# A change to a kernel

A Trainium2 kernel in Tile for eight cores. Each change is traced through the code before it is run; then its result is given, and at the end why.

## The inputs

From the reference program:

~~~python
D_MODEL = 2048
BATCH = 1
SEQ = 256
DEPTH = 1
N_MIXERS = 2
N_A_LAYERS = (DEPTH + N_MIXERS - 1) // N_MIXERS
N_B_LAYERS = DEPTH // N_MIXERS
HGRN_EXPAND = 128
HGRN_HEADS = D_MODEL // HGRN_EXPAND
HGRN_KEY_DIM = HGRN_HEADS * HGRN_EXPAND
HGRN_HEAD_V = D_MODEL // HGRN_HEADS
CHUNK = 64
CONV_WIDTH = 3
FFN_DIM = 5632
EPS = 1e-6
kernel_name = "bidir_hgrn2_shortconv_convffn_hybrid"
_drawn_inputs = setup_float32
def setup_float32(seed: int = 0) -> dict:
    key = jax.random.key(0)
    ks = jax.random.split(key, 16)
    D, K, F = D_MODEL, HGRN_KEY_DIM, FFN_DIM
    nrm = lambda k, shape, scale: jax.random.normal(k, shape, jnp.float32) * scale
    return {
        "x": nrm(ks[0], (BATCH, SEQ, D), 1.0),
        "hgrn_w_in": nrm(ks[1], (N_A_LAYERS, D, 3 * K + 2 * D), D ** -0.5),
        "hgrn_w_out": nrm(ks[2], (N_A_LAYERS, D, D), D ** -0.5),
        "hgrn_gnorm": 1.0 + nrm(ks[3], (N_A_LAYERS, HGRN_HEAD_V), 0.02),
        "hgrn_lower_bounds": nrm(ks[4], (2, N_A_LAYERS, K), 1.0),
        "sconv_w_in": nrm(ks[5], (N_B_LAYERS, D, 3 * D), D ** -0.5),
        "sconv_w_conv": nrm(ks[6], (N_B_LAYERS, CONV_WIDTH, D), CONV_WIDTH ** -0.5),
        "sconv_w_out": nrm(ks[7], (N_B_LAYERS, D, D), D ** -0.5),
        "ffn_w_in": nrm(ks[8], (DEPTH, D, 2 * F), D ** -0.5),
        "ffn_w_conv": nrm(ks[9], (DEPTH, CONV_WIDTH, 2 * F), CONV_WIDTH ** -0.5),
        "ffn_w_out": nrm(ks[10], (DEPTH, F, D), F ** -0.5),
        "norm_pre_mix": 1.0 + nrm(ks[11], (DEPTH, D), 0.02),
        "norm_post_mix": 1.0 + nrm(ks[12], (DEPTH, D), 0.02),
        "norm_pre_ffn": 1.0 + nrm(ks[13], (DEPTH, D), 0.02),
        "norm_post_ffn": 1.0 + nrm(ks[14], (DEPTH, D), 0.02),
    }
def setup_float32(seed=0):
    import zlib
    import numpy as np
    out = dict(_drawn_inputs(seed))
    spreads = {}
    factors = {'hgrn_gnorm': 3.392, 'norm_post_mix': 3.532, 'norm_pre_ffn': 3.352, 'norm_post_ffn': 4.829}
    for name, (base, spread) in spreads.items():
        noise = np.random.default_rng([zlib.crc32(name.encode()), seed]).standard_normal(out[name].shape)
        drawn = base * np.exp(spread * noise) if base else spread * noise
        out[name] = __import__('jax').numpy.asarray(drawn.astype(out[name].dtype))
    for name, factor in factors.items():
        out[name] = (out[name] * factor).astype(out[name].dtype)
    return out
def setup_inputs():
    return {k: jnp.asarray(v).astype(jnp.bfloat16) for k, v in setup_float32(0).items()}
~~~

## The kernel

This version passes the check below. Parts that the changes do not touch are left out, as marked.

~~~python
import contextlib
import dataclasses
import ml_dtypes
import numpy as np
import concourse.bass as bass
import concourse.tile as tile
from concourse import mybir
BF = mybir.dt.bfloat16
F32 = mybir.dt.float32
AF = mybir.ActivationFunctionType
ALU = mybir.AluOpType
AX = mybir.AxisListType
GROUPS = [list(range(8))]
D = 2048
SEQ = 256
FFN = 5632
FL = FFN // 8
EPS = 1e-6
BIG = 1e19
HALVES = ((0, 129), (129, 127))
NJ = (65, 64)
LEVELS = ((0, 0), (1, 1), (2, 2), (3, 3), (5, 4), (6, 5), (7, 6))
NWARM = 7
HOLDS = ((17,), (18,), (19,))
def input_shard_spec():
    cores = ("core_a", "core_b", "hbm")
    return {
        "hgrn_w_out": (None, None, cores),
        "ffn_w_out": (None, None, cores),
        "norm_post_mix": (None, cores),
        "norm_post_ffn": (None, cores),
    }
def _segment_table():
    t = np.arange(128)
    out = np.zeros((128, 9, 128), np.float32)
    def fill(slot, h, parity):
        for col in range(128):
            blk = col // h
            lo, hi = blk * h, blk * h + h
            odd = (blk % 2) if parity is None else parity
            out[(t >= lo) & (t <= col) if odd else (t > col) & (t < hi), slot, col] = 1.0
# ... lines 42 to 44 left out
    fill(8, 128, 1)
    return out.reshape(128, -1).astype(ml_dtypes.bfloat16)
def _block_masks():
    m = np.zeros((128, 5, 32), np.float32)
# ... lines 49 to 62 left out
    block = (np.arange(128)[:, None] // 32 == np.arange(128)[None, :] // 32).astype(np.float32)
    return np.concatenate([m.reshape(128, -1), full, block], axis=1).astype(ml_dtypes.bfloat16)
def _parity_table():
    p = np.zeros((8, 128, 2), np.float32)
    for r in range(8):
        p[r, :, 0] = r % 2
        p[r, :, 1] = 1 - r % 2
    return p
def kernel(tc: tile.TileContext, ins: dict, outs: list) -> None:
    nc = tc.nc
# ... lines 73 to 82 left out
    f_cv = ins["ffn_w_conv"][0]
    mult, add = ALU.mult, ALU.add
    sync_edge = mybir.DependencyInfo(mybir.DependencyClass.Sync, mybir.DependencyReason.DATA)
    with (
        tc.tile_pool(name="const", bufs=1) as cst,
        tc.tile_pool(name="keep", bufs=1) as kp,
        tc.psum_pool(name="banks", bufs=1) as pp,
    ):
        turns = {}
        def bank(b, shape, dt, name):
            if not isinstance(b, int):
                turns[b] = turns.get(b, -1) + 1
                b = b[turns[b] % len(b)]
            return pp.tile(shape, dt, name=name, tag=f"bank{b}")
        ET = mybir.EngineType
        TR, DB, ZB, XB = (6, 7), (4, 5, 1), (3, 0, 4, 5, 1, 2), (6, 7, 4, 3, 5)
        ident = cst.tile([128, 128], BF, name="ident")
        rowsA = cst.tile([16, 128], BF, name="rowsA")
        rowsN = cst.tile([16, 128], BF, name="rowsN")
        rowsB = cst.tile([5, 128], BF, name="rowsB")
        rowsC = cst.tile([6, FL], BF, name="rowsC")
        segt = cst.tile([128, 2, 9, 128], BF, name="segt")
        mskt = cst.tile([128, 5 * 32 + 256], BF, name="mskt")
        nwb = cst.tile([128, 256], BF, name="nwb")
        par = cst.tile([128, 2], F32, name="par")
        epst = cst.tile([128, 1], F32, name="epst")
        mean1 = cst.tile([128, 1], BF, name="mean1")
        mean2 = cst.tile([128, 1], BF, name="mean2")
        onesb = cst.tile([128, 128], BF, name="onesb")
        onesf = cst.tile([128, 128], F32, name="onesf")
        zero = cst.tile([128, 512], BF, name="zero")
        colsA = cst.tile([128, 16], F32, name="colsA")
        colsN = cst.tile([128, 16], F32, name="colsN")
        colsB = cst.tile([128, 5], F32, name="colsB")
        w12 = cst.tile([128, 2], F32, name="w12")
        cols2 = cst.tile([128, 7, 6], F32, name="cols2")
        colsm = cst.tile([128, 3], F32, name="colsm")
        xT = kp.tile([128, 16, SEQ], BF, name="xT")
        xoT = kp.tile([128, 2, SEQ], BF, name="xoT")
        wO1 = kp.tile([128, 16, 256], BF, name="wO1")
        wFA = kp.tile([128, 16, 2, 384], BF, name="wFA")
        wFB = kp.tile([128, 16, 2, 320], BF, name="wFB")
        wFm = kp.tile([128, 16, 2, 64], BF, name="wFm")
        wG = kp.tile([128, 8, 5, 256], BF, name="wG")
        wG2 = kp.tile([128, 4, 256], BF, name="wG2")
        malls = [kp.tile([128, 2, 8, (T + 1) // 2 * 2], BF, name=f"mall{hf}") for hf, (_, T) in enumerate(HALVES)]
        stalls = [kp.tile([128, 8, 8], F32, name=f"stall{hf}") for hf in range(2)]
        msts = [kp.tile([128, 2, 4], F32, name=f"mst{hf}") for hf in range(2)]
        mms = [kp.tile([128, 2, (T + 1) // 2 * 2], BF, name=f"mm{hf}") for hf, (_, T) in enumerate(HALVES)]
        sps = [kp.tile([128, 2, 4, T], BF, name=f"sp{hf}") for hf, (_, T) in enumerate(HALVES)]
        yall = [kp.tile([128, 8, (130, 128)[i % 2]], BF, name=f"yall{i}") for i in range(4)]
        def rsqrt(dst, src, scale=1.0):
            nc.scalar.activation(dst, src, AF.Ln, scale=scale, bias=epst[0 : src.shape[0], :])
            return nc.scalar.activation(dst, dst, AF.Exp, scale=-0.5)
        xv = x2d.rearrange("(g p) d -> p g d", p=128)
        wv = w_in.rearrange("(c p) (s n) -> p c s n", p=128, s=5)
        def stat_mm(pst, hf, ct, ks, first):
            t0, T = HALVES[hf]
            nj = NJ[hf]
            for j in range(2):
                lo = 0 if j == 0 else T - nj
                for k in ks:
                    nc.tensor.matmul(pst[0:nj, j, k : k + 1], sps[hf][:, ct, k, lo : lo + nj], (mean2 if k == 1 else mean1)[:], start=first and j + k == 0, stop=ct == 1, skip_group_check=True)
        def ffw(c, j):
            if j < 10:
                w, k = (wFA, j % 5) if j % 5 < 3 else (wFB, j % 5 - 3)
                return w[:, c, j // 5, k * 128 : k * 128 + 128]
            return wFm[:, c].rearrange("p s n -> p (s n)")
        def pair(jj):
            return (jj, jj + 5) if jj < 5 else (10,)
        T0 = HALVES[0][1]
        pbs, bs = [], [kp.tile([128, 2, T0], F32, name="b0")]
        def input_term(k, cs):
            for c in cs:
                if c == 0:
                    pbs.append(bank(4, [128, 2, 136], F32, f"pb{k}"))
                for i, j in enumerate(pair(k)):
                    nc.tensor.matmul(pbs[k][:, i, 0:T0], ffw(c, j), xT[:, c, 0:T0], start=c + i == 0, stop=c == 15, skip_group_check=True)
            if c == 15:
                nc.scalar.copy(bs[k][:], pbs[k][:, :, 0:T0])
        with tc.tile_pool(name="stage1", bufs=1) as s1:
            E = [[s1.tile([128, 3, n, 256], BF, name=f"E{i}{p}") for p, n in enumerate((4, 5))] for i in range(2)]
            wA = s1.tile([128, 16, 2, 256], BF, name="wA")
            wB = s1.tile([128, 16, 256], BF, name="wB")
            wC = s1.tile([128, 16, 2, 256], BF, name="wC")
            wCf = wC[:].rearrange("p c s n -> p (c s n)").rearrange("p (a g n) -> p a g n", a=2, g=2)
            xr = [wCf[:, 0, g, :] for g in range(2)]
            def load_x(eng, lo, n):
                eng.dma_start(wCf[:, 0, :, lo * 256 : (lo + n) * 256], xv[:, :, lo * 256 : (lo + n) * 256])
            def load_w(dst, s, i):
                nc.sync.dma_start(dst, wv[:, 4 * i : 4 * i + 4, s, bass.ds(pid * 256, 256)])
# ... lines 174 to 186 left out
                    load_x(nc.sync, 6, 2)
            for i in range(4):
                load_w(wB[:, 4 * i : 4 * i + 4], 0, i)
                if i == 0:
                    nc.sync.dma_start(segt[:, 0], seg_c[:, :].rearrange("p (b c) -> p b c", b=9))
            nc.sync.dma_start(mskt[:], msk_c[:, :])
            def hold(i, ins):
                tc.add_manual_dep(wfd[i].ins, ins.ins.name, sync_edge, reason="exchange first")
            nc.gpsimd.memset(epst[:], EPS)
            for m in mms + msts:
                nc.gpsimd.memset(m[:], 0.0)
            nc.gpsimd.memset(mean1[:], 1.0 / D)
            nc.gpsimd.memset(mean2[:], 2.0 / D)
            nc.gpsimd.memset(onesb[:], 1.0)
            nc.gpsimd.memset(onesf[:], 1.0)
            pidg = nc.gpsimd.partition_id()
            nc.gpsimd.dma_start(rowsB[0:2, :], ins["norm_post_mix"][0].rearrange("(c p) -> c p", p=128))
            nc.gpsimd.dma_start(rowsB[2:4, :], ins["norm_pre_ffn"][0].rearrange("(c p) -> c p", p=128)[bass.ds(pidg * 2, 2), :])
            nc.gpsimd.dma_start(rowsB[4:5, :], ins["hgrn_gnorm"][:, :])
# ... lines 206 to 208 left out
            def pick(ap, h, odd):
                return ap.rearrange("p d (b two h) -> p d b two h", two=2, h=h)[:, :, :, odd, :]
            for slot, lvl in LEVELS + ((4, 7), (8, 7)):
                h = 1 << lvl
                for odd in range(2):
# ... lines 214 to 217 left out
                    else:
                        a, b, c = (pick(v, h, odd)[:, 0] for v in (segt[:, 1, slot : slot + 1], segt[:, 0, slot : slot + 1], ident[:].unsqueeze(1)))
                    nc.gpsimd.tensor_tensor(a, b, c, ALU.subtract if odd else add)
            xw0 = s1.tile([128, 16, SEQ], BF, name="xw0")
            ssqh = cst.tile([128, 2, 2], F32, name="ssqh")
            ssq0 = cst.tile([128, 2], F32, name="ssq0")
            r0 = cst.tile([128, 2], F32, name="r0")
            nr0 = cst.tile([128, 2], F32, name="nr0")
            wAf = wA[:].rearrange("p c s n -> p (c s n)")
            wBf = wB[:].rearrange("p c n -> p (c n)")
            L = wAf[:, 0:1024].rearrange("p (g n) -> p g n", g=2)
# ... lines 229 to 232 left out
            S = [s1.tile([128, 3, 256], BF, name=f"S{i}") for i in range(2)]
            dgr = s1.tile([128, 2, 128], BF, name="dgr")
            r0b = s1.tile([128, 256], F32, name="r0b")
            kd = s1.tile([128, 2, 256], BF, name="kd")
            AT = wBf[:, 1024:2048].rearrange("p (a b c) -> p a b c", a=2, b=2)
            spread = [s1.tile([128, 2, 4, 32], BF, name=f"spread{i}") for i in range(2)]
            comp = s1.tile([128, 2, 2, 32], BF, name="comp")
            sq = [s1.tile([128, 256], BF, name=f"sq{i}") for i in range(2)]
            rs = [scr[:, 2048 + 256 * i : 2304 + 256 * i] for i in range(2)]
            yt = [scr[:, 256 * i : 256 * i + 256] for i in range(2)]
            ysb = [s1.tile([128, SEQ], BF, name=f"ysb{i}") for i in range(2)]
            with tc.tile_pool(name="tmp", bufs=2) as tp:
                pw = bank(0, [128, 512], F32, "pw")
                for i in range(NWARM):
                    nc.tensor.matmul(pw[:], zero[:, 0:128], zero[:], start=True, stop=True)
                pf = [bank(1 + g, [128, 512], F32, f"pf{g}") for g in range(2)]
                def gates(cs):
                    for c in cs:
                        for g in range(2):
                            nc.tensor.matmul(pf[g][:], xw0[:, c, g * 128 : g * 128 + 128], wA[:, c].rearrange("p s n -> p (s n)"), start=c == 0, stop=c == 15)
                region = contextlib.ExitStack()
                region.enter_context(tc.manual_schedule(engines={ET.PE, ET.Activation, ET.DVE}))
                if True:
                    pts = []
                    def turn(k):
                        pt = bank(XB, [128, 2, 256], BF, "pt")
                        pts.append(pt)
                        for cc in range(2):
                            for g in range(2):
                                c = 2 * k + cc
                                nc.tensor.transpose(pt[:, cc, g * 128 : g * 128 + 128], xr[g][:, c * 128 : c * 128 + 128], ident[:])
                    def scaled_x(dst, cols, k):
                        for cc in range(2):
                            c = 2 * k + cc
                            nc.vector.tensor_scalar(dst[:, c, :], pts[k][:, cc, :], cols[:, c : c + 1], None, mult)
                    def columns(dst, rows, n):
                        p = bank(0, [128, 16], BF, "pr")
                        nc.tensor.transpose(p[:, 0:n], rows[:], ident[0:n, 0:n])
                        nc.vector.tensor_copy(dst[:], p[:, 0:n])
                    for h in range(2):
                        for g in range(2):
                            cs = slice(1024 * h, 1024 * h + 1024)
                            nc.scalar.activation(wCf[:, 1, g, cs], xr[g][:, cs], AF.Square, accum_out=ssqh[:, h, g : g + 1])
                    turn(0)
                    columns(colsA, rowsA, 16)
# ... lines 278 to 317 left out
                for i in range(16, len(wfd)):
                    tc.add_manual_dep(wfd[i].ins, wfd[i - (4 if i == 16 else 2 if i < 20 else 3)].ins.name, sync_edge, reason="short queue")
                es = {}
                def proj(dst, w, lo, hi):
                    for i in range(lo, hi):
                        c, hd = i // 2, i % 2
                        nc.tensor.matmul(dst[:, hd, :], w(c)[:, hd * 128 : hd * 128 + 128], xw0[:, c, :], start=i == 0, stop=c == 15, skip_group_check=True)
# ... lines 325 to 338 left out
                def scaled_v():
                    for hd, g, pv in vs_ready:
                        nc.scalar.mul(vs[:, g, hd * 128 : hd * 128 + 128], pv[:, g, :], r0[:, g : g + 1])
                    vs_ready.clear()
                left = [128]
                def fill(n, it=[]):
                    n = max(0, min(n, left[0]))
                    left[0] -= n
                    if not it:
                        it.append(work())
                    while n > 0:
                        n -= next(it[0])
                def silu_a(key, ps):
                    i = "qg".index(key)
                    zz, e = (scr[:, k : k + 512].rearrange("p (h n) -> p h n", h=2) for k in (512 * i, 2048 + 512 * i))
                    es[key] = zz, e
                    nc.vector.tensor_mul(zz, ps[:], r0b[:].unsqueeze(1).to_broadcast([128, 2, 256]))
                    if i:
                        fold(1, 1)
                    nc.scalar.activation(e, zz, AF.Exp, scale=-1.0)
                    nc.vector.tensor_scalar(e, e, BIG, 1.0, ALU.min, add)
                def silu_b(key):
                    nc.scalar.activation(es[key][1], es[key][1], AF.Ln)
                def silu_c(key):
                    nc.scalar.activation(es[key][1], es[key][1], AF.Exp, scale=-1.0)
                def Ev(hd, slot):
                    return E[hd][slot > 3][:, :, slot - 4 * (slot > 3), :]
                def decay(hd, i):
                    part, d, g = i // 4, i // 2 % 2, i % 2
                    lo, n = (4 + g, 4) if part else (1, 3)
                    pd = bank(DB, [128, 4, 128], F32, "pd")
                    nc.tensor.matmul(pd[:, 0:n], L[:, g, d * 256 + hd * 128 : d * 256 + hd * 128 + 128], segt[:, d, lo : lo + n, :], start=True, stop=True)
                    nc.scalar.activation(E[hd][part][:, 2 - 2 * d, lo - 4 * part : lo - 4 * part + n, g * 128 : g * 128 + 128], pd[:, 0:n], AF.Exp, scale=-1.0)
                def keys(hd):
                    pk = bank(TR, [128, 2, 256], BF, "pk")
                    for d in range(2):
                        for g in range(2):
                            nc.tensor.transpose(pk[:, 1 - d, g * 128 : g * 128 + 128], kr[:, g, d * 256 + hd * 128 : d * 256 + hd * 128 + 128], ident[:])
                    nc.vector.tensor_copy(S[hd][:, 0:3:2, :], pk[:])
                    nc.gpsimd.tensor_add(kd[:, hd, :], S[hd][:, 0, :], S[hd][:, 2, :])
                def queries(hd):
                    zz, e = es["q"]
                    nc.vector.tensor_mul(S[hd][:, 1, :], zz[:, hd], e[:, hd])
                def nearest(hd):
                    row = [128, 2, 256]
                    qb = S[hd][:, 1:2, :].to_broadcast(row)
                    v = Ev(hd, 0)
                    for odd in range(2):
                        nc.gpsimd.tensor_copy(pick(v[:, 1:2, :], 1, odd), pick(S[hd][:, 2 - 2 * odd : 3 - 2 * odd, :], 1, odd))
                    nc.vector.tensor_mul(v[:, 0:3:2, :], S[hd][:, 0:3:2, :], qb)
                    nc.vector.tensor_sub(v[:, 0:3:2, :], qb, v[:, 0:3:2, :])
                def fold(hd, part):
                    for slot, lvl in LEVELS[1:4] if part == 0 else LEVELS[4:]:
                        h = 1 << lvl
                        eng = nc.gpsimd if slot in (6, 7) else nc.vector
                        for odd in range(2):
                            o = slice(odd, odd + 2) if h < 32 else slice(0, 3, 2)
                            eng.tensor_mul(pick(Ev(hd, slot)[:, o, :], h, odd), pick(Ev(hd, slot)[:, 0:3:2, :], h, odd), pick(S[hd][:, 1 - odd : 3 - odd, :], h, odd))
                    if part:
                        for slot, odd in ((4, 0), (8, 1)):
                            c = odd * 128
                            nc.vector.tensor_mul(Ev(hd, slot)[:, 0:3:2, c : c + 128], Ev(hd, slot)[:, 0:3:2, c : c + 128], S[hd][:, 1 - odd : 3 - odd, c : c + 128])
# ... lines 401 to 413 left out
                def near_sum(hd, pc):
                    prod = tp.tile([128, 2, 5, 32], BF, name="prod", tag="prod")
                    nc.vector.tensor_mul(prod[:], pc[:], mskt[:, 0:160].rearrange("p (l t) -> p l t", t=32).unsqueeze(1).to_broadcast([128, 2, 5, 32]))
                    with nc.allow_low_precision("masked terms, one per row"):
                        nc.vector.tensor_reduce(comp[:, hd], prod[:].rearrange("p g l t -> p g t l"), AX.X, add)
                    nc.vector.tensor_mul(spread[hd][:], comp[:, hd].unsqueeze(2).to_broadcast([128, 2, 4, 32]), mskt[:, 288:416].rearrange("p (j t) -> p j t", j=4).unsqueeze(1).to_broadcast([128, 2, 4, 32]))
# ... lines 420 to 434 left out
                def far_copy(hd, pa):
                    nc.scalar.copy(AT[:, hd].rearrange("p a b -> p (a b)")[:, 128:384], pa[:].rearrange("p a b -> p (a b)")[:, 128:384])
                def far_sum(hd, pa):
                    paf = pa[:].rearrange("p a b -> p (a b)")
                    af = AT[:, hd].rearrange("p a b -> p (a b)")
                    ad = af.rearrange("p (a b) -> p a b", b=128)[:, 0:4:3, :]
                    pd_ = paf.rearrange("p (a b) -> p a b", b=128)[:, 0:4:3, :]
                    nc.vector.tensor_mul(ad, pd_, mskt[:, 160:288].unsqueeze(1).to_broadcast([128, 2, 128]))
                    nc.vector.tensor_add(ad, ad, spread[hd][:].rearrange("p g j t -> p g (j t)"))
                def heads_out(hd, sg):
                    nc.tensor.matmul(po[hd][:], vs[:, sg, hd * 128 : hd * 128 + 128], AT[:, hd, sg, :], start=sg == 0, stop=sg == 1, skip_group_check=True)
                def head_square(hd):
                    nc.scalar.activation(sq[hd][:], po[hd][:], AF.Square, scale=128**-0.5)
                def head_gate(hd):
                    nc.vector.scalar_tensor_tensor(yt[hd], po[hd][:], colsB[:, 4:5], Gt[:, hd, :], mult, mult)
                def head_mean(hd):
                    pn = bank(TR, [128, 256], F32, "pn")
                    nc.tensor.matmul(pn[:], onesb[:], sq[hd][:], start=True, stop=True)
                    rsqrt(rs[hd], pn[:])
                def send_y(hd):
                    for i, (lo, n) in enumerate(((0, 130), (128, 128))):
                        ya = yall[2 * hd + i][:]
                        y0 = 130 if i else 0
                        yi = nc.vector.tensor_mul(ysb[hd][:, y0 : lo + n], yt[hd][:, y0 : lo + n], rs[hd][:, y0 : lo + n])
                        for k in HOLDS[hd] if i else ():
                            hold(k, yi)
                        with tc.collective(replica_groups=GROUPS, shared_outs=[ya], sems=1, stream=f"y{hd}{i}") as cc:
                            inc = cc.remote_dma_broadcast_einops(ya, ysb[hd][:, lo : lo + n], remote_sem=cc.sems[0], repeat="R p t -> S p R t")
                            cc.wait_inc(cc.sems[0], inc, acquire=[ya])
                with region:
                    pq = bank(3, [128, 2, 256], F32, "pq")
# ... lines 466 to 470 left out
                    for g in range(2):
                        nc.scalar.activation(ev[g], pf[g][:], AF.Exp, scale=nr0[:, g : g + 1])
                        nc.vector.tensor_scalar(uv[g], ev[g], BIG, 1.0, ALU.min, add)
                    for g in range(2):
                        nc.scalar.activation(uv[g], uv[g], AF.Ln)
# ... lines 476 to 480 left out
                    for g in range(2):
# ... lines 482 to 484 left out
                        nc.vector.scalar_tensor_tensor(kr[:, g, :], ev[g], BIG, uv[g], ALU.min, mult)
                    wq = lambda c: wB[:, c, :]
                    pg = bank(0, [128, 2, 256], F32, "pg")
                    proj(pq, wq, 0, 12)
# ... lines 489 to 511 left out
                    for i in range(8):
                        fill(6 if i < 4 else 4)
                        decay(1, i)
                        if i == 3:
                            nearest(1)
                            fold(1, 0)
                    for hf, (t0, T) in enumerate(HALVES):
                        nc.gpsimd.tensor_mul(sps[hf][:, :, 3, :], xoT[:, :, t0 : t0 + T], xoT[:, :, t0 : t0 + T])
                    fill(64 - 128 + left[0])
                    pc0 = near(0)
# ... lines 522 to 557 left out
        with (
            tc.tile_pool(name="stage2", bufs=1) as s2,
            tc.tile_pool(name="tmp2", bufs=2) as tp,
        ):
            x1o = s2.tile([128, 2, SEQ], BF, name="x1o")
            z = s2.tile([128, 11, SEQ + 2], BF, name="z")
            acts, aalls = [], []
            for hf, (t0, T) in enumerate(HALVES):
                acts.append(s2.tile([128, 6, 128], BF, name=f"act{hf}"))
                aalls.append(s2.tile([128, 8, 6, 128], BF, name=f"aall{hf}"))
            if True:
                mws = [s2.tile([128, 2, T], BF, name=f"mw{hf}") for hf, (_, T) in enumerate(HALVES)]
                pms = [[bank(((1, 2), (3, 0))[hf][ct], [128, 136], F32, f"pm{hf}") for ct in range(2)] for hf in range(2)]
                def mview(hf):
                    return malls[hf][:, :, :, 0 : HALVES[hf][1]].rearrange("p h r t -> p r h t")
                def warm(n):
                    pw = bank(TR, [128, 512], F32, "pw")
                    for i in range(n):
                        nc.tensor.matmul(pw[:], zero[:, 0:128], zero[:], start=True, stop=True)
                def wout(head, hf, ct, rs=range(8)):
                    t0, T = HALVES[hf]
                    ya, lo = yall[2 * head + hf], hf
                    for r in rs:
                        nc.tensor.matmul(pms[hf][ct][:, 0:T], wO1[:, 2 * r + head, ct * 128 : ct * 128 + 128], ya[:, r, lo : lo + T], start=head + r == 0, stop=head == 1 and r == 7, skip_group_check=True)
                firsts = []
                def payload(hf, ct):
                    T = HALVES[hf][1]
                    msg = mms[hf][:, ct, 0:T]
                    if ct == 0:
                        firsts.append(nc.vector.tensor_scalar(msg, pms[hf][ct][:, 0:T], w12[:, ct : ct + 1], None, mult))
                    else:
                        late = nc.scalar.mul(msg, pms[hf][ct][:, 0:T], w12[:, ct : ct + 1])
                        tc.add_manual_dep(late.ins, firsts[hf].ins.name, sync_edge, reason="message order")
                def send_m(hf, ct, n):
                    mm, mall = mms[hf][:, ct : ct + n], malls[hf][:, ct : ct + n]
                    with tc.collective(replica_groups=GROUPS, shared_outs=[mall], sems=1, stream=f"m{hf}{ct}") as cc:
                        inc = cc.remote_dma_broadcast_einops(mall, mm, remote_sem=cc.sems[0], repeat="R p c t -> S p c R t")
                        cc.wait_inc(cc.sems[0], inc, acquire=[mall])
                def post(hf, between=lambda: None):
                    t0, T = HALVES[hf]
                    sp, mw = sps[hf], mws[hf]
                    for ct in (1, 0):
                        wp = colsB[:, ct : ct + 1]
                        if ct == 0:
                            nc.vector.tensor_scalar(mw[:, ct, :], pms[hf][ct][:, 0:T], wp, None, mult)
                        else:
                            nc.scalar.mul(mw[:, ct, :], pms[hf][ct][:, 0:T], wp)
                    def squares():
                        for ct in (1, 0):
                            nc.scalar.activation(sp[:, ct, 0, :], pms[hf][ct][:, 0:T], AF.Square)
                    if hf == 0:
                        squares()
                    for ct in range(2):
                        nc.vector.tensor_mul(sp[:, ct, 2, :], mw[:, ct, :], mw[:, ct, :])
                        nc.vector.tensor_mul(sp[:, ct, 1, :], mw[:, ct, :], xoT[:, ct, t0 : t0 + T])
                        if ct == 0:
                            between()
                            if hf:
                                squares()
                psts = {}
                def stats(hf):
                    psts[hf] = bank(TR, [128, 2, 4], F32, "pst")
                    for ct in range(2):
                        stat_mm(psts[hf], hf, ct, range(4), ct == 0)
                def share(hf):
                    nj = NJ[hf]
                    mst, pst = msts[hf], psts[hf]
                    nc.vector.tensor_copy(mst[0:nj], pst[0:nj])
                    with tc.collective(replica_groups=GROUPS, shared_outs=[stalls[hf][:]], sems=1, stream=f"s{hf}") as cc:
                        inc = cc.remote_dma_broadcast_einops(stalls[hf][:], mst[:].rearrange("p j k -> p (j k)"), remote_sem=cc.sems[0], repeat="R p t -> S p R t")
                        cc.wait_inc(cc.sems[0], inc, acquire=[stalls[hf][:]])
                h2s, r2s = [], []
                st_, rr_, dg1_, dg2_, r1b_ = [], [], [], [], []
                for hf, (t0, T) in enumerate(HALVES):
                    st_.append(s2.tile([65, 2, 4], F32, name=f"st{hf}"))
                    rr_.append(s2.tile([65, 2, 2], F32, name=f"rr{hf}"))
                    dg1_.append(s2.tile([65, 2, 65], BF, name=f"dg1{hf}"))
                    dg2_.append(s2.tile([65, 2, 65], F32, name=f"dg2{hf}"))
                    r1b_.append(s2.tile([128, T], BF, name=f"r1b{hf}"))
                    r2s.append(s2.tile([128, T], F32, name=f"r2{hf}"))
                    h2s.append(s2.tile([128, 16, T], BF, name=f"h2{hf}"))
                def norm_a(hf):
                    t0, T = HALVES[hf]
                    nj = NJ[hf]
                    st, rr, dg1 = st_[hf], rr_[hf], dg1_[hf]
                    ri = nc.vector.tensor_reduce(st[0:nj].rearrange("p j k -> p (j k)"), stalls[hf][0:nj].rearrange("p r k -> p k r"), AX.X, add)
                    if hf == 0:
                        for i in HOLDS[2]:
                            hold(i, ri)
                    rsqrt(rr[0:nj, 0, :], st[0:nj, :, 0])
                def norm_a2(hf):
                    t0, T = HALVES[hf]
                    nj = NJ[hf]
                    st, rr, dg1 = st_[hf], rr_[hf], dg1_[hf]
                    q1, q2 = rr[0:nj, 0, :], rr[0:nj, 1, :]
                    idb = ident[0:nj, 0:nj].unsqueeze(1).to_broadcast([nj, 2, nj])
                    nc.vector.tensor_mul(dg1[0:nj, :, 0:nj], idb, q1.unsqueeze(2).to_broadcast([nj, 2, nj]))
                    pb = bank(TR, [128, T], F32, "pb")
                    for j in range(2):
                        lo = 0 if j == 0 else T - nj
                        nc.tensor.matmul(pb[:, lo : lo + nj], onesb[0:nj, :], dg1[0:nj, j, 0:nj], start=True, stop=True, skip_group_check=True)
                    nc.vector.tensor_mul(q2, st[0:nj, :, 2], q1)
                    if hf == 0:
                        piece(0, 0, 1, pb)
                    nc.vector.tensor_copy(r1b_[hf][:], pb[:])
                def norm_b(hf):
                    nj = NJ[hf]
                    st, rr = st_[hf], rr_[hf]
                    q1, q2 = rr[0:nj, 0, :], rr[0:nj, 1, :]
                    nc.vector.tensor_add(q2, q2, st[0:nj, :, 1])
                    nc.vector.tensor_mul(q2, q2, q1)
                    nc.vector.tensor_add(q2, q2, st[0:nj, :, 3])
                    rsqrt(q2, q2)
                def piece(hf, r, n, rb=None):
                    t0, T = HALVES[hf]
                    hv = h2s[hf][:, 2 * r : 2 * r + 2 * n, :]
                    nc.vector.tensor_mul(hv.rearrange("p (r h) t -> p r h t", h=2), mview(hf)[:, r : r + n], (rb or r1b_[hf])[:].unsqueeze(1).unsqueeze(1).to_broadcast([128, n, 2, T]))
                    nc.vector.tensor_add(hv, hv, xT[:, 2 * r : 2 * r + 2 * n, t0 : t0 + T])
                def resid(hf):
                    t0, T = HALVES[hf]
                    nc.gpsimd.tensor_mul(x1o[:, :, t0 : t0 + T], mws[hf][:], r1b_[hf][:].unsqueeze(1).to_broadcast([128, 2, T]))
                    nc.gpsimd.tensor_add(x1o[:, :, t0 : t0 + T], x1o[:, :, t0 : t0 + T], xoT[:, :, t0 : t0 + T])
                def norm_c(hf):
                    t0, T = HALVES[hf]
                    nj = NJ[hf]
                    rr, dg2 = rr_[hf], dg2_[hf]
                    idb = ident[0:nj, 0:nj].unsqueeze(1).to_broadcast([nj, 2, nj])
                    nc.vector.tensor_mul(dg2[0:nj, :, 0:nj], idb, rr[0:nj, 1, :].unsqueeze(2).to_broadcast([nj, 2, nj]))
                    pb = bank(TR, [128, T], F32, "pb")
                    for j in range(2):
                        lo = 0 if j == 0 else T - nj
                        nc.tensor.matmul(pb[:, lo : lo + nj], onesf[0:nj, :], dg2[0:nj, j, 0:nj], start=True, stop=True, skip_group_check=True)
                    nc.scalar.copy(r2s[hf][:], pb[:])
                def mixed(i):
                    nc.scalar.copy(wFm[:, 4 * i : 4 * i + 4], wFB[:, 4 * i : 4 * i + 4, :, 256:320])
                def tap(j, t):
                    return cols2[:, j % 5, 2 * t + j // 5 : 2 * t + j // 5 + 1] if j < 10 else colsm[:, t : t + 1]
                def glue(hf, jj):
                    js, a0 = pair(jj), hf * 128
                    n = len(js)
                    a = acts[hf]
                    cv = [tp.tile([128, 2, 128], BF, name=f"cv{t}", tag=f"cv{t}", bufs=3) for t in range(3)]
# ... lines 700 to 705 left out
                    s = tp.tile([128, 128], BF, name="sg", tag="sg", bufs=3)
# ... lines 707 to 713 left out
                def send(hf, j0, j1):
                    a, al = acts[hf], aalls[hf]
                    with tc.collective(replica_groups=GROUPS, shared_outs=[al[:, :, j0:j1, :]], sems=1, stream=f"a{hf}{j0}") as cc:
                        inc = cc.remote_dma_broadcast_einops(al[:, :, j0:j1, :], a[:, j0:j1, :], remote_sem=cc.sems[0], repeat="R p j t -> S p R j t")
                        cc.wait_inc(cc.sems[0], inc, acquire=[al[:, :, j0:j1, :]])
                def scale_rows(hf, jj, pz):
                    t0, T = HALVES[hf]
                    js = pair(jj)
                    n = len(js)
                    nc.vector.tensor_mul(z[:, js[0] : js[-1] + 1 : 5, 1 + t0 : 1 + t0 + T], pz[:, 0:n, 0:T], r2s[hf][:].unsqueeze(1).to_broadcast([128, n, T]))
                def up(hf, jj):
                    T = HALVES[hf][1]
                    pz = bank(ZB, [128, 2, 136], F32, "pz")
                    for i, j in enumerate(pair(jj)):
                        for c in range(16):
                            nc.tensor.matmul(pz[:, i, 0:T], ffw(c, j), h2s[hf][:, c, :], start=c + i == 0, stop=c == 15, skip_group_check=True)
                    scale_rows(hf, jj, pz)
                    glue(hf, jj)
                with tc.manual_schedule(engines={ET.PE, ET.Activation, ET.DVE}):
                    nc.vector.memset(z[:, :, 0 : SEQ + 2 : SEQ + 1], 0.0)
                    for ct in range(2):
                        wout(0, 0, ct)
                    wout(0, 1, 0)
                    for ct in range(2):
                        wout(1, 0, ct)
                        payload(0, ct)
                        send_m(0, ct, 1)
                    post(0)
                    wout(0, 1, 1)
                    wout(1, 1, 0)
                    wout(1, 1, 1, range(3))
                    stats(0)
                    share(0)
                    wout(1, 1, 1, range(3, 8))
                    for ct in range(2):
                        payload(1, ct)
                    send_m(1, 0, 2)
                    post(1, lambda: norm_a(0))
                    pa = bank(5, [128, 2, 136], F32, "pa0")
                    def mixer_term(ct, rs):
                        for r in rs:
                            for i, j in enumerate(pair(0)):
                                nc.tensor.matmul(pa[:, i, 0:T0], ffw(2 * r + ct, j), mview(0)[:, r, ct, :], start=ct + r + i == 0, stop=ct == 1 and r == 7, skip_group_check=True)
                    mixer_term(0, range(8))
                    mixer_term(1, range(4))
                    pr2 = bank(4, [128, 7, 8], BF, "pr2")
                    for j in range(7):
                        lo = j * 128 if j < 6 else 576
                        n = min(128, FL - lo)
                        nc.tensor.transpose(pr2[0:n, j, 0:6], rowsC[:, lo : lo + n], ident[0:6, 0:6])
                    stats(1)
                    norm_a2(0)
                    mixer_term(1, range(4, 8))
                    pz = [bank(1 + k, [128, 2, 136], F32, "pz") for k in range(2)]
                    def part(cs):
                        for c in cs:
                            for k in range(2):
                                for i, j in enumerate(pair(1 + k)):
                                    nc.tensor.matmul(pz[k][:, i, 0:T0], ffw(c, j), h2s[0][:, c, :], start=c + i == 0, stop=c == 15, skip_group_check=True)
                    share(1)
                    piece(0, 1, 1)
                    part(range(0, 4))
# ... lines 776 to 783 left out
                    part(range(11, 14))
                    norm_a2(1)
                    norm_b(1)
                    tc.keep_in_program_order(nc.scalar.preload_act_table_set("silu_and_others"))
# ... lines 788 to 791 left out
                    za = s2.tile([128, 2, T0], F32, name="za")
                    row = [128, 2, T0]
                    nc.vector.tensor_mul(za[:], pa[:, :, 0:T0], r1b_[0][:].unsqueeze(1).to_broadcast(row))
                    nc.vector.tensor_add(za[:], za[:], bs[0][:])
                    nc.vector.tensor_mul(z[:, 0:6:5, 1 : 1 + T0], za[:], r2s[0][:].unsqueeze(1).to_broadcast(row))
                    for k in range(2):
                        scale_rows(0, 1 + k, pz[k])
# ... lines 799 to 802 left out
                with tc.manual_schedule(engines={ET.PE}):
# ... lines 804 to 813 left out
                    a5s = [s2.tile([128, 4, 128], BF, name=f"a5{hf}") for hf in range(2)]
                    def merge(hf):
                        nc.vector.tensor_add(a5s[hf][:], aalls[hf][:, 0:8:2, 5, :], aalls[hf][:, 1:8:2, 5, :])
                    for jj in range(3):
                        up(1, jj)
                    x1r = s2.tile([128, 2, 256], BF, name="x1r")
                    x1all = s2.tile([128, 8, 2, 256], BF, name="x1all")
                    for g in range(2):
# ... lines 822 to 824 left out
                        nc.vector.tensor_copy(x1r[:, g, :], px[:].rearrange("p a b -> p (a b)"))
                    with tc.collective(replica_groups=GROUPS, shared_outs=[x1all[:]], sems=1, stream="x1") as cc:
                        inc = cc.remote_dma_broadcast_einops(x1all[:], x1r[:], remote_sem=cc.sems[0], repeat="R p g t -> S p R g t")
                        cc.wait_inc(cc.sems[0], inc, acquire=[x1all[:]])
                    send(1, 0, 3)
                    merge(0)
# ... lines 831 to 834 left out
                fins = [s2.tile([128, 2, 8, 65], F32, name=f"fin{hf}") for hf in range(2)]
                fms = s2.tile([128, 1], F32, name="fms")
                fss = s2.tile([128, 8, 1], F32, name="fss")
                bias = [s2.tile([128, 1], F32, name=f"bias{hf}") for hf in range(2)]
                r3s = [s2.tile([128, 1], F32, name=f"r3{hf}") for hf in range(2)]
                ov = out[0].rearrange("(g p) (r n) -> p g r n", p=128, r=8)
                def down(hf, n, pf2, js):
                    al = aalls[hf]
                    cs = slice(128 * n, 128 * n + 128)
                    for j in js:
                        for r in range(8 if j < 5 else 4):
                            if j < 5:
                                nc.tensor.matmul(pf2[:], al[:, r, j, :], wG[:, r, j, cs], start=j + r == 0, stop=False)
                            else:
                                nc.tensor.matmul(pf2[:], a5s[hf][:, r, :], wG2[:, r, cs], start=False, stop=r == 3)
                def ship(buf, msg, name, pat):
                    with tc.collective(replica_groups=GROUPS, shared_outs=[buf], sems=1, stream=name) as cc:
                        inc = cc.remote_dma_broadcast_einops(buf, msg, remote_sem=cc.sems[0], repeat=pat)
                        cc.wait_inc(cc.sems[0], inc, acquire=[buf])
                def power(hf, n, pf2):
                    cs = slice(128 * n, 128 * n + 128)
                    apart = hf + n == 2
                    msg = s2.tile([128, 65], F32, name=f"msg{hf}{n}")
                    fin = fins[hf][:, n]
                    jk = tp.tile([128, 128], BF, name="jk", tag="jk")
                    nc.scalar.activation(jk[:], pf2[:], AF.Square, scale=D**-0.5, accum_out=fms[:] if apart else msg[:, 64:65])
                    if apart:
                        ship(fss[:], fms[:], "fs", "R p t -> S p R t")
                    nc.vector.tensor_mul(msg[:, 0:64].bitcast(BF), pf2[:], nwb[:, cs])
                    k = 64 if apart else 65
                    ship(fin[:, :, 0:k], msg[:, 0:k], f"f{hf}{n}", "R p t -> S p R t")
                def first_sum(hf):
                    fs = nc.vector.tensor_reduce(bias[hf][:], fins[hf][:, 0, :, 64:65].rearrange("p r o -> p (r o)"), AX.X, add)
                    nc.vector.tensor_scalar(bias[hf][:], bias[hf][:], EPS, None, add)
                    for o in outs0 if hf else ():
                        tc.add_manual_dep(o.ins, fs.ins.name, sync_edge, reason="exchange first")
                def finish(hf):
                    r3 = r3s[hf]
                    nc.vector.tensor_reduce(r3[:], (fss[:] if hf else fins[hf][:, 1, :, 64:65]).rearrange("p r o -> p (r o)"), AX.X, add)
                    nc.scalar.activation(r3[:], r3[:], AF.Ln, bias=bias[hf][:])
                    nc.scalar.activation(r3[:], r3[:], AF.Exp, scale=-0.5)
                def combine(hf):
                    r3 = r3s[hf]
                    ob = tp.tile([128, 8, 256], BF, name="ob", tag="ob")
                    def scaled(eng, lo, hi):
                        eng(ob[:, lo:hi, :].rearrange("p r (n t) -> p n r t", n=2), fins[hf][:, :, lo:hi, 0:64].bitcast(BF), r3[:])
                    vmul = lambda o, i, sc: nc.vector.tensor_scalar(o, i, sc, None, mult)
                    def plus(eng, lo, hi):
                        eng.tensor_add(ob[:, lo:hi, :], ob[:, lo:hi, :], x1all[:, lo:hi, hf, :])
                    def store(lo, hi):
                        outs0.append(nc.sync.dma_start(ov[:, hf, lo:hi, :], ob[:, lo:hi, :]))
# ... lines 886 to 897 left out
                def residual():
                    pcs = [bank(TR, [128, 2, 256], F32, "pcs") for _ in range(2)]
                    for i in range(2):
                        nc.tensor.matmul(pcs[i][:], ident[:], x1all[:, 3 + 2 * i : 5 + 2 * i, 1, :], start=True, stop=False, skip_group_check=True)
                    return pcs
                def combine_last(pcs):
                    r3 = r3s[1]
                    ob = tp.tile([128, 8, 256], BF, name="ob", tag="ob")
                    dgo = s2.tile([128, 128], BF, name="dgo")
                    fv1 = fins[1][:, :, :, 0:64].bitcast(BF)
                    obv = ob[:].rearrange("p r (n t) -> p n r t", n=2)
                    def store(lo, hi):
                        return tc.keep_in_program_order(nc.sync.dma_start(ov[:, 1, lo:hi, :], ob[:, lo:hi, :]))
# ... lines 911 to 949 left out
~~~

## The check

Each version is built for the chip and then run in the instruction-level simulator with its race detector on. The run must end, and the outputs must be finite and agree with the reference within bounds. A version can fail by a data race, a semaphore race, a deadlock, NaN or inf, wrong values, a read of memory that it has not written, or a refusal by the build. The simulator fills memory that was never written with NaN and refuses most reads of bytes that still belong to an earlier tile. Tile gives a tile its slot at its first write; tiles of one tag take their slots in the order in which the code first writes them, while other ready work may be reordered; a deadlock over slots is found when the kernel is built.

## Change 1, to the kernel above

~~~diff
--- before.py
+++ after.py
@@ -21,7 +21,7 @@
 NJ = (65, 64)
 LEVELS = ((0, 0), (1, 1), (2, 2), (3, 3), (5, 4), (6, 5), (7, 6))
 NWARM = 7
-HOLDS = ((17,), (18,), (19,))
+HOLDS = ((), (17,), (18,), (19,))
 def input_shard_spec():
     cores = ("core_a", "core_b", "hbm")
     return {
@@ -127,6 +127,8 @@
         wG2 = kp.tile([128, 4, 256], BF, name="wG2")
         malls = [kp.tile([128, 2, 8, (T + 1) // 2 * 2], BF, name=f"mall{hf}") for hf, (_, T) in enumerate(HALVES)]
         stalls = [kp.tile([128, 8, 8], F32, name=f"stall{hf}") for hf in range(2)]
+        stalla = kp.tile([128, 8, 2], F32, name="stalla")
+        msta = kp.tile([128, 2], F32, name="msta")
         msts = [kp.tile([128, 2, 4], F32, name=f"mst{hf}") for hf in range(2)]
         mms = [kp.tile([128, 2, (T + 1) // 2 * 2], BF, name=f"mm{hf}") for hf, (_, T) in enumerate(HALVES)]
         sps = [kp.tile([128, 2, 4, T], BF, name=f"sp{hf}") for hf, (_, T) in enumerate(HALVES)]
@@ -193,7 +195,7 @@
             def hold(i, ins):
                 tc.add_manual_dep(wfd[i].ins, ins.ins.name, sync_edge, reason="exchange first")
             nc.gpsimd.memset(epst[:], EPS)
-            for m in mms + msts:
+            for m in mms + msts + [msta]:
                 nc.gpsimd.memset(m[:], 0.0)
             nc.gpsimd.memset(mean1[:], 1.0 / D)
             nc.gpsimd.memset(mean2[:], 2.0 / D)
@@ -593,6 +595,8 @@
                     with tc.collective(replica_groups=GROUPS, shared_outs=[mall], sems=1, stream=f"m{hf}{ct}") as cc:
                         inc = cc.remote_dma_broadcast_einops(mall, mm, remote_sem=cc.sems[0], repeat="R p c t -> S p c R t")
                         cc.wait_inc(cc.sems[0], inc, acquire=[mall])
+                def square(hf, ct):
+                    nc.scalar.activation(sps[hf][:, ct, 0, :], pms[hf][ct][:, 0 : HALVES[hf][1]], AF.Square)
                 def post(hf, between=lambda: None):
                     t0, T = HALVES[hf]
                     sp, mw = sps[hf], mws[hf]
@@ -602,30 +606,31 @@
                             nc.vector.tensor_scalar(mw[:, ct, :], pms[hf][ct][:, 0:T], wp, None, mult)
                         else:
                             nc.scalar.mul(mw[:, ct, :], pms[hf][ct][:, 0:T], wp)
-                    def squares():
-                        for ct in (1, 0):
-                            nc.scalar.activation(sp[:, ct, 0, :], pms[hf][ct][:, 0:T], AF.Square)
-                    if hf == 0:
-                        squares()
                     for ct in range(2):
                         nc.vector.tensor_mul(sp[:, ct, 2, :], mw[:, ct, :], mw[:, ct, :])
                         nc.vector.tensor_mul(sp[:, ct, 1, :], mw[:, ct, :], xoT[:, ct, t0 : t0 + T])
                         if ct == 0:
                             between()
                             if hf:
-                                squares()
+                                for c in (1, 0):
+                                    square(hf, c)
                 psts = {}
-                def stats(hf):
+                def stats(hf, ks=range(4)):
                     psts[hf] = bank(TR, [128, 2, 4], F32, "pst")
                     for ct in range(2):
-                        stat_mm(psts[hf], hf, ct, range(4), ct == 0)
-                def share(hf):
+                        stat_mm(psts[hf], hf, ct, ks, ct == 0)
+                def share(hf, early=False):
                     nj = NJ[hf]
-                    mst, pst = msts[hf], psts[hf]
-                    nc.vector.tensor_copy(mst[0:nj], pst[0:nj])
-                    with tc.collective(replica_groups=GROUPS, shared_outs=[stalls[hf][:]], sems=1, stream=f"s{hf}") as cc:
-                        inc = cc.remote_dma_broadcast_einops(stalls[hf][:], mst[:].rearrange("p j k -> p (j k)"), remote_sem=cc.sems[0], repeat="R p t -> S p R t")
-                        cc.wait_inc(cc.sems[0], inc, acquire=[stalls[hf][:]])
+                    mst, pst, stall = msts[hf], psts[hf], stalls[hf]
+                    if early:
+                        nc.vector.tensor_copy(msta[0:nj], pst[0:nj, :, 0])
+                        msg, stall = msta[:], stalla
+                    else:
+                        nc.vector.tensor_copy(mst[0:nj], pst[0:nj])
+                        msg = mst[:].rearrange("p j k -> p (j k)")
+                    with tc.collective(replica_groups=GROUPS, shared_outs=[stall[:]], sems=1, stream=f"s{hf}{early}") as cc:
+                        inc = cc.remote_dma_broadcast_einops(stall[:], msg, remote_sem=cc.sems[0], repeat="R p t -> S p R t")
+                        cc.wait_inc(cc.sems[0], inc, acquire=[stall[:]])
                 h2s, r2s = [], []
                 st_, rr_, dg1_, dg2_, r1b_ = [], [], [], [], []
                 for hf, (t0, T) in enumerate(HALVES):
@@ -636,27 +641,34 @@
                     r1b_.append(s2.tile([128, T], BF, name=f"r1b{hf}"))
                     r2s.append(s2.tile([128, T], F32, name=f"r2{hf}"))
                     h2s.append(s2.tile([128, 16, T], BF, name=f"h2{hf}"))
+                def full_sum(hf):
+                    nj = NJ[hf]
+                    return nc.vector.tensor_reduce(st_[hf][0:nj].rearrange("p j k -> p (j k)"), stalls[hf][0:nj].rearrange("p r k -> p k r"), AX.X, add)
                 def norm_a(hf):
                     t0, T = HALVES[hf]
                     nj = NJ[hf]
                     st, rr, dg1 = st_[hf], rr_[hf], dg1_[hf]
-                    ri = nc.vector.tensor_reduce(st[0:nj].rearrange("p j k -> p (j k)"), stalls[hf][0:nj].rearrange("p r k -> p k r"), AX.X, add)
                     if hf == 0:
-                        for i in HOLDS[2]:
+                        nc.vector.tensor_reduce(st[0:nj, :, 0], stalla[0:nj].rearrange("p r j -> p j r"), AX.X, add)
+                    else:
+                        ri = full_sum(hf)
+                        for i in HOLDS[3]:
                             hold(i, ri)
                     rsqrt(rr[0:nj, 0, :], st[0:nj, :, 0])
                 def norm_a2(hf):
                     t0, T = HALVES[hf]
                     nj = NJ[hf]
                     st, rr, dg1 = st_[hf], rr_[hf], dg1_[hf]
-                    q1, q2 = rr[0:nj, 0, :], rr[0:nj, 1, :]
+                    q1 = rr[0:nj, 0, :]
                     idb = ident[0:nj, 0:nj].unsqueeze(1).to_broadcast([nj, 2, nj])
-                    nc.vector.tensor_mul(dg1[0:nj, :, 0:nj], idb, q1.unsqueeze(2).to_broadcast([nj, 2, nj]))
+                    di = nc.vector.tensor_mul(dg1[0:nj, :, 0:nj], idb, q1.unsqueeze(2).to_broadcast([nj, 2, nj]))
+                    if hf == 0:
+                        for i in HOLDS[2]:
+                            hold(i, di)
                     pb = bank(TR, [128, T], F32, "pb")
                     for j in range(2):
                         lo = 0 if j == 0 else T - nj
                         nc.tensor.matmul(pb[:, lo : lo + nj], onesb[0:nj, :], dg1[0:nj, j, 0:nj], start=True, stop=True, skip_group_check=True)
-                    nc.vector.tensor_mul(q2, st[0:nj, :, 2], q1)
                     if hf == 0:
                         piece(0, 0, 1, pb)
                     nc.vector.tensor_copy(r1b_[hf][:], pb[:])
@@ -664,6 +676,10 @@
                     nj = NJ[hf]
                     st, rr = st_[hf], rr_[hf]
                     q1, q2 = rr[0:nj, 0, :], rr[0:nj, 1, :]
+                    q1, q2 = rr[0:nj, 0, :], rr[0:nj, 1, :]
+                    if hf == 0:
+                        full_sum(0)
+                    nc.vector.tensor_mul(q2, st[0:nj, :, 2], q1)
                     nc.vector.tensor_add(q2, q2, st[0:nj, :, 1])
                     nc.vector.tensor_mul(q2, q2, q1)
                     nc.vector.tensor_add(q2, q2, st[0:nj, :, 3])
@@ -736,13 +752,18 @@
                     wout(0, 1, 0)
                     for ct in range(2):
                         wout(1, 0, ct)
+                        if ct == 0:
+                            square(0, 0)
                         payload(0, ct)
                         send_m(0, ct, 1)
-                    post(0)
+                    square(0, 1)
                     wout(0, 1, 1)
-                    wout(1, 1, 0)
+                    wout(1, 1, 0, range(3))
+                    stats(0, range(1))
+                    post(0, lambda: share(0, True))
+                    wout(1, 1, 0, range(3, 8))
                     wout(1, 1, 1, range(3))
-                    stats(0)
+                    stats(0, range(1, 4))
                     share(0)
                     wout(1, 1, 1, range(3, 8))
                     for ct in range(2):
@@ -761,8 +782,8 @@
                         lo = j * 128 if j < 6 else 576
                         n = min(128, FL - lo)
                         nc.tensor.transpose(pr2[0:n, j, 0:6], rowsC[:, lo : lo + n], ident[0:6, 0:6])
+                    norm_a2(0)
                     stats(1)
-                    norm_a2(0)
                     mixer_term(1, range(4, 8))
                     pz = [bank(1 + k, [128, 2, 136], F32, "pz") for k in range(2)]
                     def part(cs):
~~~

### Trace

1. Hunks, in the order of the diff.
   - `HOLDS` gains a leading `()`. `HOLDS[0]` and `HOLDS[1]` serve `send_y`, and `HOLDS[2]` and `HOLDS[3]` the norms.
   - New SBUF tiles are `stalla` [128,8,2] F32 and `msta` [128,2] F32, 72 bytes per partition together.
   - The GpSimd memset loop takes `msta` as well.
   - New `square(hf, ct)` writes `sps[hf][:, ct, 0, :]` from `pms[hf][ct]`.
   - `post` loses `squares()`. For hf=1 it calls `square` for c = 1, 0.
   - `stats(hf, ks)` takes a new `bank(TR, ...)` tile per call and passes `ks` to `stat_mm`.
   - `share(hf, early)` sends either `msta` to `stalla` or `mst` to `stalls[hf]`. Streams are `s0True`, `s0False` and `s1False`.
   - `full_sum` is new. `norm_a(0)` reduces `stalla`; `norm_a(1)` reduces `stalls[1]` and holds `wfd[19]`.
   - `norm_a2` drops the `q2` product and holds `wfd[18]` on `di`. `norm_b` gains `full_sum(0)` and the `q2` product.
   - The main order now has early squares, `stats(0, range(1))`, `share(0, True)` inside `post(0)`, a split `wout(1, 1, 0)`, then `stats(0, range(1, 4))` and `share(0)`.
   - `norm_a2(0)` moves ahead of `stats(1)`.

2. `HOLDS` indices. In `send_y(hd)`, hd=0 gives `()` and hd=1 gives `(17,)`; `norm_a2(0)` gives 18 and `norm_a(1)` gives 19. No index runs past four entries. What `wfd[17..19]` load, and where `norm_a(1)` is called, stand in omitted lines, so nothing about a cycle through them can be derived here.

3. `msta` and `stalla`. The memset writes all 128 rows of `msta`, then `nc.vector.tensor_copy(msta[0:nj], pst[0:nj, :, 0])` overwrites rows 0..64, with [65,2] on both sides. The broadcast sends [128,2] from each of 8 cores into [128,8,2], so all of `stalla` is written. `norm_a(0)` reads `stalla[0:65]` as p j r, shape [65,2,8], reduced over 8 into `st[0:65, :, 0]`, shape [65,2]. Shapes and writers agree.

4. Squares. `square(0, 0)` follows `wout(1, 0, 0)`, and `square(0, 1)` follows the ct=1 trip, so both `pms[0]` groups are complete in program order. ScalarE reads PSUM and writes bf16 to SBUF, which is legal. Does `stats(0, range(1))` find its operand? It reads only `sps[0][:, ct, 0, :]`, both halves of which those two calls write. It does.

5. Early statistics, by hand. With `ks = range(1)`, hf=0, T=129, nj=65:
   - ct=0, j=0, k=0: `start=first and j + k == 0` is True; column 0 is written.
   - ct=0, j=1, k=0, lo=64: start False; column 4 is written. Its bit was cleared by the previous start over the whole bank, so it overwrites.
   - ct=1, j=0 and j=1: both accumulate.

   The early `share` reads `pst[0:65, :, 0]`, which is columns 0 and 4 exactly. This part is sound.

6. Is the early tile still the one that `share(0, True)` reads? `post(0, lambda: share(0, True))` runs `between()` after ct=0, before the second `stats(0, ...)` rebinds `psts[0]`. `psts[0]` is therefore the early tile. The DVE copy waits for PE matmuls issued before `post`, and these wait only for squares issued earlier on ScalarE. No loop is visible.

7. Late statistics. `stats(0, range(1, 4))` executes `psts[hf] = bank(TR, [128, 2, 4], F32, "pst")` again. `TR` is `(6, 7)`, and `turns` moves on by one per call, so this tile sits in the other bank from the early one. It is a new tile in any case. The matmuls:
   - ct=0, j=0, k=1: `first` True, j + k = 1, start False; column 1.
   - k=2 and k=3: start False; columns 2 and 3.
   - j=1, k=1..3: j + k is 2..4, start False; columns 5, 6, 7.
   - ct=1: `first` False, start False throughout.

   Not one matmul of this tile has `start=True`, and columns 0 and 4 are never written.

8. Consequence of the missing start. The Trainium skill's PSUM page says that a matmul without `first_mm` adds where the written bit is set and overwrites where it is clear, and that the bits outlive a tile. Banks 6 and 7 served earlier `TR` tiles, such as `pn` in `head_mean`, a [128,256] F32 output with `start=True` that sets the bits of columns 0..255 on all quadrants. If the last user of this bank left those bits set, the six columns accumulate onto another tile's data. The omitted lines before stage 2 could hold later users of bank 6 or 7, but they do not give this tile a clear of its own.

9. Consequence of the unwritten columns. `share(0)` then runs the non-early branch: `nc.vector.tensor_copy(mst[0:nj], pst[0:nj])`. This reads all of [65,2,4], including columns 0 and 4, which nobody wrote under this tile; the k=0 sums are in the early tile in the other bank. Could an earlier write belong to the same tile? No: the tile came from a fresh `pp.tile` call, and its only writers are the matmuls of step 7. The read therefore meets another tile's bytes, or never-written ones. This does not depend on schedule or on the state of the bits.

10. Would the value matter if the read were allowed? `full_sum(0)` copies the k=0 sums into `st[:, :, 0]`, after `norm_a(0)` has consumed the good ones; `norm_b` uses only k=1, 2, 3. So the k=0 junk would be dead, while the k=1..3 sums of step 8 feed `r2s` and would be wrong. The check refuses such a read before the values count.

11. Remaining places.
    - `norm_a2(0)` before `stats(1)`: the `TR` sequence becomes early pst, late pst, `pb`, then the half-1 pst. `pb` reuses the early tile's bank, whose reader is `share(0, True)`; the half-1 pst reuses the late tile's bank, whose reader is `share(0)`. Both readers are issued earlier.
    - `norm_b`: the `q2` product now reads `st[..., 2]` after `full_sum(0)`, or after `norm_a(1)`'s `full_sum` for hf=1, so it has a writer.
    - `wout(1, 1, 0)` splits into r = 0..2 and 3..7, with stop only at r=7; the accumulation is unchanged.
    - `stats(1)` uses the default `range(4)` and keeps its start.

12. Weighing. Two faults come from the split of `stats(0)`: the second group never starts its accumulation, and its tile is copied whole with columns 0 and 4 unwritten. Both concern bytes of an earlier tile. The non-starting matmuls come first, accumulating onto such bytes if the bits are set; the DVE copy that follows reads them with certainty. The expected first failure is a read of memory that holds another tile's data or was never written. Wrong values are the alternative should such a read be let through.

Verdict before the run: it reads memory that it has not written, or goes out of bounds (chance of passing: 4 in 100).

### Result

The version read memory that it had not written, or went out of bounds.

~~~text
concourse.bass_interp.WorkerFailure: Worker process crashed during simulation: 1 (exit code 1), 2 (exit code 1), 3 (exit code 1), 4 (exit code 1), 5 (exit code 1), 6 (exit code 1), 7 (exit code 1), 8 (exit code 1)
Worker 1 raised RuntimeError: Attempt to read data for psum tensor pst_1039 (id: 54) accessed memory that's potentially conflicting with
- pn_880 (line 96, id: 48)
(The other workers' errors are in this exception's `raised`, and on stderr.)
~~~

## Trying a fix

Steps 7 to 9 found it: `pst_1039` is the late tile of `stats(0, range(1, 4))`, over `pn_880` of `head_mean`. A repair must start its group at the first listed column and copy only columns written; recomputing k=0 would give back part of the split.

~~~diff
--- before.py
+++ after.py
@@ -145,5 +145,5 @@
                 lo = 0 if j == 0 else T - nj
                 for k in ks:
-                    nc.tensor.matmul(pst[0:nj, j, k : k + 1], sps[hf][:, ct, k, lo : lo + nj], (mean2 if k == 1 else mean1)[:], start=first and j + k == 0, stop=ct == 1, skip_group_check=True)
+                    nc.tensor.matmul(pst[0:nj, j, k : k + 1], sps[hf][:, ct, k, lo : lo + nj], (mean2 if k == 1 else mean1)[:], start=first and j == 0 and k == ks[0], stop=ct == 1, skip_group_check=True)
         def ffw(c, j):
             if j < 10:
@@ -627,5 +627,5 @@
                         msg, stall = msta[:], stalla
                     else:
-                        nc.vector.tensor_copy(mst[0:nj], pst[0:nj])
+                        nc.vector.tensor_copy(mst[0:nj, :, 1 - hf : 4], pst[0:nj, :, 1 - hf : 4])
                         msg = mst[:].rearrange("p j k -> p (j k)")
                     with tc.collective(replica_groups=GROUPS, shared_outs=[stall[:]], sems=1, stream=f"s{hf}{early}") as cc:
~~~

The late group now clears its bits at j=0, k=1, and the copy for half 0 takes k = 1 to 3 only. `msts[0]` keeps its memset zeros in k=0, whose sum nothing reads after `norm_a(0)`. Half 1 still starts at k=0 and copies all four. What remains is a fault the first one hid: the moved hold on `wfd[19]`. That leaves a moderate doubt. Chance of passing: 84 in 100.

The patched version passed the check.

The run confirms that the two edited lines together pass; it tested neither alone, and the patched version was not run on a chip. The patch cures both faults and gives up no part of the split. The try is too strict where it says what a repair must do: a VectorE memset of the whole late tile to zero before its matmuls would also serve on trn2, since adding to zero and overwriting zero give the same sums. That repair was not run. The `k=0` columns still travel as zeros, and `full_sum(0)` writes their sum over `st[:, :, 0]`. That nothing reads it later is a guess as far as left-out lines go. The doubt over `wfd[19]` did not come true.

## Why change 1 failed

The check's text gives one rule, that most reads of an earlier tile's bytes are refused. The Trainium skill's PSUM page gives the other, that a matmul without `first_mm` adds where the bit is set. Before the change `range(4)` kept both: k=0 started the group, and the four k filled every column.

On a chip, by that page, sums added onto old data would likely reach `r2s` through `norm_b`; the two unwritten columns look dead in the printed lines.

The trace in hindsight. The forecast was right. Steps 7 to 9 decided it. Recounted, six columns are written of eight, and `turns` does put the late tile in the other `TR` bank from the early one. The message does not say whether a matmul or the copy met the refusal.

Step 6 is false where it says "these wait only for squares issued earlier on ScalarE": the early matmuls also read `mean1`, written by a GpSimd memset, and their tile needs its bank released. Step 4 has the same slip where it says that the early statistics read only `sps[0][:, ct, 0, :]`: `mean1` is their other operand.

Step 8 gave `pn` as one possible earlier user of the bank, and the message confirms it. Step 2 left the `wfd` holds open; the patched version keeps them and passes. The missing start and the whole copy of the late tile are both absent from the patched version; half 1, whose eight columns are all written, is still copied whole.

To carry over. When an accumulation group is split over two PSUM tiles, check that each tile's first matmul still gets `start=True` under the new index range, or that the tile is set to zero before its matmuls, and that each copy out reads only columns that were written under that tile.
